# A change to a kernel

A Trainium2 kernel in Tile. Each change is traced through the code before it is run; then its result is given, and at the end why.

## The inputs

From the reference program:

~~~python
D_MODEL = 1024
BATCH = 1
SEQ = 256
DEPTH = 2
CONV_WIDTH = D_MODEL
CONV_K = 3
ATTN_GROUPS = ((128, 1), (512, 4), (2048, 16))
HEADS_PER_GROUP = 8
HEAD_DIM = 64
ATTN_BLK = 128
ATTN_OUT = HEADS_PER_GROUP * HEAD_DIM
ROPE_THETA = 10000.0
GMLP_WIDTH = D_MODEL
GMLP_GROUPS = 8
GMLP_GROUP_DIM = GMLP_WIDTH // GMLP_GROUPS
GMLP_CHUNK = 128
D_FF = ((-(-8 * D_MODEL // 3)) + 255) // 256 * 256
ALPHA = (2 * DEPTH) ** 0.25
BETA = (8 * DEPTH) ** -0.25
LN_EPS = 1e-5
GROUP_COL = HEADS_PER_GROUP * HEAD_DIM
SPLIT_SIZES = ([D_MODEL] * 3 + [CONV_WIDTH] * 3 + [GROUP_COL] * (3 * len(ATTN_GROUPS)) + [GMLP_WIDTH] * 2)
N_IN = sum(SPLIT_SIZES)
kernel_name = 'hybrid_conv_dilattn_gmlp_deepnorm'
_drawn_inputs = setup_inputs
def setup_inputs(seed: int = 0) -> dict:
    key = jax.random.key(seed)
    ks = jax.random.split(key, 24)
    f32 = jnp.float32
    def nrm(k, shape, fan_in, scale=1.0):
        return jax.random.normal(k, shape, f32) * (scale * fan_in ** -0.5)
    col_scale = np.ones((N_IN,), np.float32)
    off = 3 * D_MODEL + 3 * CONV_WIDTH
    for g in range(len(ATTN_GROUPS)):
        vs = off + (3 * g + 2) * GROUP_COL
        col_scale[vs:vs + GROUP_COL] = BETA
    x = jax.random.normal(ks[0], (BATCH, SEQ, D_MODEL), f32)
    offset = jax.random.randint(ks[1], (BATCH, 1), 0, 4096, dtype=jnp.int32)
    positions = (offset + jnp.arange(SEQ, dtype=jnp.int32)[None, :]).astype(jnp.int32)
    return {
        'x': x,
        'positions': positions,
        'w_in': nrm(ks[2], (DEPTH, D_MODEL, N_IN), D_MODEL) * jnp.asarray(col_scale),
        'conv_w': nrm(ks[3], (DEPTH, CONV_K, CONV_WIDTH), CONV_K),
        'gmlp_ln_g': 1.0 + 0.02 * jax.random.normal(ks[4], (DEPTH, GMLP_WIDTH), f32),
        'gmlp_ln_b': 0.02 * jax.random.normal(ks[5], (DEPTH, GMLP_WIDTH), f32),
        'w_s': nrm(ks[6], (DEPTH, GMLP_GROUPS, GMLP_CHUNK, GMLP_CHUNK), GMLP_CHUNK),
        'b_s': 1.0 + 0.1 * jax.random.normal(ks[7], (DEPTH, GMLP_GROUPS, GMLP_CHUNK), f32),
        'p_a': nrm(ks[8], (DEPTH, CONV_WIDTH, D_MODEL), CONV_WIDTH, BETA),
        'p_b': nrm(ks[9], (DEPTH, ATTN_OUT, D_MODEL), ATTN_OUT, BETA),
        'p_c': nrm(ks[10], (DEPTH, GMLP_WIDTH, D_MODEL), GMLP_WIDTH, BETA),
        'w_o': nrm(ks[11], (DEPTH, D_MODEL, D_MODEL), D_MODEL, BETA),
        'ln1_g': 1.0 + 0.02 * jax.random.normal(ks[12], (DEPTH, D_MODEL), f32),
        'ln1_b': 0.02 * jax.random.normal(ks[13], (DEPTH, D_MODEL), f32),
        'w_gate': nrm(ks[14], (DEPTH, D_MODEL, D_FF), D_MODEL),
        'w_up': nrm(ks[15], (DEPTH, D_MODEL, D_FF), D_MODEL, BETA),
        'w_down': nrm(ks[16], (DEPTH, D_FF, D_MODEL), D_FF, BETA),
        'ln2_g': 1.0 + 0.02 * jax.random.normal(ks[17], (DEPTH, D_MODEL), f32),
        'ln2_b': 0.02 * jax.random.normal(ks[18], (DEPTH, D_MODEL), f32),
    }
def setup_inputs(seed=0):
    import zlib
    import numpy as np
    out = dict(_drawn_inputs(seed))
    spreads = {}
    factors = {'gmlp_ln_g': 50.831, 'gmlp_ln_b': 48.495, 'b_s': 6.37, 'p_b': 4.326}
    for name, (base, spread) in spreads.items():
        noise = np.random.default_rng([zlib.crc32(name.encode()), seed]).standard_normal(out[name].shape)
        drawn = base * np.exp(spread * noise) if base else spread * noise
        out[name] = __import__('jax').numpy.asarray(drawn.astype(out[name].dtype))
    for name, factor in factors.items():
        out[name] = (out[name] * factor).astype(out[name].dtype)
    return out
~~~

## The kernel

This version passes the check below.

~~~python
import math
from collections import deque
from contextlib import ExitStack
import numpy as np
import concourse.bass as bass
import concourse.tile as tile
from concourse import mybir
from concourse._compat import with_exitstack
F32 = mybir.dt.float32
F32R = mybir.dt.float32r
I32 = mybir.dt.int32
AF = mybir.ActivationFunctionType
OP = mybir.AluOpType
D = 1024
S = 256
DEPTH = 2
HD = 64
NH = 8
NG = 3
DIL = (1, 4, 16)
GCOL = NH * HD
DFF = 2816
N_IN = 12800
OFF_GATE = 0
OFF_B = 3 * D
OFF_C = 4 * D
OFF_H = 5 * D
OFF_ATT = 6 * D
OFF_U = OFF_ATT + 9 * GCOL
OFF_V = OFF_U + D
ALPHA = (2 * DEPTH) ** 0.25
EPS = 1e-5
NEG = -1.0e30
MAGIC = 12582912.0
PIECE = 512
RAW = 3
NS = 72
SPARE = 11
TICK = 1300
CALM = 8
LOW = 4
HIGH = 8
TOP = 10
WAIT = 5
PACE = 0.4
C_ID = 0
C_FREQ = 128
C_SGN = C_FREQ + 1
C_TRI = C_SGN + 1
C_M = C_TRI + 128
C_N = C_M + 2 * 512
TWO_PI = 2 * math.pi
PI_PARTS = (6.283203125, -1.7818063497543335e-05, 2.4308402678243113e-10)
PI_REST = -1.7817820655182004e-05
T20 = (0.053710938, -0.00010341406, 3.8022847e-09)
T9 = (0.4873047, 2.6166439e-05, 9.111355e-09)
def constants():
    c = np.zeros((128, C_N), np.float32)
    i = np.arange(128)
    c[:, C_ID:C_ID + 128] = np.eye(128)
    tok = np.arange(S).reshape(128, 2).T.reshape(-1)
    for t in range(2):
        own = slice(t * 128, (t + 1) * 128)
        m = C_M + t * 512
        for g, (keys, n) in enumerate(((slice(0, S), S), (own, 128), (own, 128))):
            dist = tok[own, None] - tok[None, keys]
            ok = (dist >= 0) & (dist % DIL[g] == 0) & (dist <= 128 * DIL[g])
            c[:, m:m + n] = np.where(ok, 0.0, NEG)
            m += n
    c[:, C_TRI:C_TRI + 128] = i[:, None] <= i[None, :]
    c[:, C_FREQ] = (10000.0 ** (-(i % 32) / 32.0)).astype(np.float32)
    c[:, C_SGN] = np.where(i % 64 < 32, -1.0, 1.0)
    return c
@with_exitstack
def trunk(ctx: ExitStack, tc: tile.TileContext, a, out):
    nc = tc.nc
    V = nc.vector
    PS = bass.MemoryType.PSUM
    cp = ctx.enter_context(tc.tile_pool(name="cp", bufs=1))
    wp = ctx.enter_context(tc.tile_pool(name="wp", bufs=RAW))
    sl = ctx.enter_context(tc.tile_pool(name="sl", bufs=NS))
    tp = ctx.enter_context(tc.tile_pool(name="tp", bufs=2))
    pa = ctx.enter_context(tc.tile_pool(name="pa", bufs=4, space=PS))
    pt = ctx.enter_context(tc.tile_pool(name="pt", bufs=4, space=PS))
    ctx.enter_context(tc.manual_schedule())
    live = [0]
    def flat(name, dt=F32):
        live[0] += 1
        assert live[0] <= NS, name
        return sl.tile([128, 512], dt, tag="slot", name=name)
    def slot(name, dt=F32):
        return flat(name, dt).rearrange("p (b s) -> p b s", b=2)
    def free(n=1):
        live[0] -= n
    def small(name, shape, bufs=2):
        return tp.tile(list(shape), F32, tag=name, name=name, bufs=bufs)
    def acc():
        return pa.tile([128, 512], F32, tag="acc", name="acc")
    def trp():
        return pt.tile([128, 512], F32, tag="trp", name="trp")
    con = cp.tile([128, C_N], F32, name="con")
    ident = con[:, C_ID:C_ID + 128]
    xt = cp.tile([128, 2, D], F32, name="xt")
    xh = cp.tile([128, 8, S], F32R, name="xh")
    xl = cp.tile([128, 8, S], F32R, name="xl")
    cos = cp.tile([128, S], F32, name="cos")
    sin = cp.tile([128, S], F32, name="sin")
    eps = cp.tile([128, 1], F32, name="eps")
    half_pi = cp.tile([128, 1], F32, name="half_pi")
    cnt = dict(loaded=0, split=0, made=0, front=0, hold=3, calm=0)
    panels = []
    class Panel:
        def __init__(self, src, kc, nw):
            self.src, self.kc, self.nw = src, kc, nw
            self.n = kc * nw // PIECE
            self.h, self.l = [], []
        def load(self, parts=1, between=lambda: None):
            self.raw = wp.tile([128, 2048], F32, tag="raw", name="raw")
            raw = self.raw[:, :self.kc * self.nw].rearrange("p (k n) -> p k n", k=self.kc)
            src = self.src.rearrange("(k p) n -> p k n", p=128)
            n = self.kc // parts
            for i in range(0, self.kc, n):
                nc.sync.dma_start(raw[:, i:i + n], src[:, i:i + n])
                if i == 0:
                    between()
        def piece(self):
            r = self.raw[:, len(self.h) * PIECE:(len(self.h) + 1) * PIECE]
            h, l = flat("wh", F32R), flat("wl", F32R)
            split(h, l, r)
            self.h.append(h)
            self.l.append(l)
        def at(self, k, c, n):
            i, o = divmod(k * self.nw + c, PIECE)
            while len(self.h) <= i:
                piece()
            cnt["front"] = max(cnt["front"], self.first + i + 1)
            return self.h[i][:, o:o + n], self.l[i][:, o:o + n]
    def split(h, l, src):
        nc.scalar.activation(h, src, AF.Copy)
        V.tensor_tensor(l, src, h.bitcast(F32), op=OP.subtract)
    def load_to(n, *x):
        while cnt["loaded"] < min(n, len(panels)):
            panels[cnt["loaded"]].load(*x)
            cnt["loaded"] += 1
    def piece():
        p = panels[cnt["split"]]
        load_to(cnt["split"] + 1)
        p.piece()
        cnt["made"] += 1
        if len(p.h) == p.n:
            cnt["split"] += 1
            load_to(cnt["split"] + RAW)
    def used(n=1):
        free(2 * n)
    hooks = deque()
    slow = deque()
    timed = []
    clock = [0, 0, 0]
    def soon(n, f):
        timed.append((clock[1] + n, f))
    def tick():
        clock[1] += 1
        loaded = False
        while timed and timed[0][0] <= clock[1]:
            timed.pop(0)[1]()
            loaded = True
        if hooks:
            hooks.popleft()()
        clock[2] += PACE if slow else 0
        if clock[2] >= 1:
            clock[2] -= 1
            slow.popleft()()
            loaded = True
        lead = cnt["made"] - cnt["front"]
        if clock[1] <= cnt["calm"] and lead >= CALM:
            n = 0
        elif lead < LOW:
            n = 2
        elif loaded:
            n = 1 if lead < HIGH else 0
        elif slow:
            n = 2 if lead < TOP else 1
        else:
            n = 1 + (clock[1] % 2 and not hooks)
        for _ in range(n):
            if cnt["made"] != cnt["hold"] and cnt["split"] < len(panels) and live[0] + 2 + SPARE <= NS:
                piece()
    def spend(ns):
        clock[0] += ns
        if clock[0] >= TICK:
            clock[0] -= TICK
            tick()
    def mm3(o, hl, rhs_h, rhs_l, first, last):
        nc.tensor.matmul(o, lhsT=hl[0], rhs=rhs_h, start=first, stop=False)
        nc.tensor.matmul(o, lhsT=hl[0], rhs=rhs_l, start=False, stop=False)
        nc.tensor.matmul(o, lhsT=hl[1], rhs=rhs_h, start=False, stop=last)
    def feat(p, rhs):
        ps = acc()
        for b in range(2):
            for k in range(p.kc):
                mm3(ps[:, b * S:(b + 1) * S], p.at(k, b * 128, 128), *rhs(k), k == 0, k == p.kc - 1)
                if b == 1 and k % 2 == 1:
                    used()
                if b == 0 or k < p.kc - 1:
                    spend(327)
        spend(327)
        return ps.rearrange("p (b s) -> p b s", b=2)
    def toks(ps, lhs, p, k, c, n, first, last):
        h, l = p.at(k, c, n)
        nc.tensor.matmul(ps, lhsT=lhs[0], rhs=h, start=first, stop=False)
        nc.tensor.matmul(ps, lhsT=lhs[0], rhs=l, start=False, stop=False)
        nc.tensor.matmul(ps, lhsT=lhs[1], rhs=h, start=False, stop=last)
        if not last:
            spend(1.28 * n)
    def xf(k):
        return xh[:, k, :], xl[:, k, :]
    def by_residue(x):
        if len(x.shape) == 2:
            return x.rearrange("p (q m) -> p m q", m=2)
        return x.rearrange("p b (q m) -> p b m q", m=2)
    def xres(k, t):
        return by_residue(xh[:, k, :])[:, t], by_residue(xl[:, k, :])[:, t]
    def xtok(k, t):
        c = slice(t * 128, (t + 1) * 128)
        return xh[:, k, c], xl[:, k, c]
    def ytok(y, k, t):
        c = slice(t * 128, (t + 1) * 128)
        return y[k // 2][0][:, k % 2, c], y[k // 2][1][:, k % 2, c]
    def to_features(t, q):
        ps = trp()
        for k in range(4):
            nc.tensor.transpose(ps[:, k * 128:(k + 1) * 128], xt[:, t, (4 * q + k) * 128:(4 * q + k + 1) * 128], ident)
        c = (slice(None), slice(4 * q, 4 * q + 4), slice(t * 128, (t + 1) * 128))
        split(xh[c], xl[c], ps.rearrange("p (k s) -> p k s", k=4))
    def load_gb(g, b, dma=nc.gpsimd.dma_start):
        gb = []
        for v in (g, b):
            for h in range(2):
                s = flat("gb")
                dma(s, v[h * 512:(h + 1) * 512].partition_broadcast(128))
                gb.append(s)
        return gb
    def norm(src, stats, gb, done=lambda h: None):
        mv = small("mv", (128, 2))
        V.bn_aggr(mv, stats.rearrange("p a b -> p (a b)"))
        sd = small("sd", (128, 4))
        mean = mv[:, 0:1]
        nc.scalar.activation(sd[:, 0:1], mv[:, 1:2], AF.Sqrt, bias=eps)
        V.tensor_scalar(sd[:, 3:4], mv[:, 1:2], EPS, None, op0=OP.add)
        V.scalar_tensor_tensor(src[0], src[0], mean, gb[0], op0=OP.subtract, op1=OP.mult)
        V.reciprocal(sd[:, 1:2], sd[:, 0:1])
        V.scalar_tensor_tensor(sd[:, 2:3], sd[:, 1:2], sd[:, 3:4], sd[:, 1:2], op0=OP.mult, op1=OP.mult)
        V.tensor_scalar(sd[:, 3:4], sd[:, 2:3], -0.5, 1.5, op0=OP.mult, op1=OP.add)
        V.tensor_tensor(sd[:, 0:1], sd[:, 3:4], sd[:, 1:2], op=OP.mult)
        V.scalar_tensor_tensor(src[0], src[0], sd[:, 0:1], gb[2], op0=OP.mult, op1=OP.add)
        done(0)
        V.scalar_tensor_tensor(src[1], src[1], mean, gb[1], op0=OP.subtract, op1=OP.mult)
        V.scalar_tensor_tensor(src[1], src[1], sd[:, 0:1], gb[3], op0=OP.mult, op1=OP.add)
        done(1)
    def x_half(t, h):
        return xt[:, t, h * 512:(h + 1) * 512]
    x_st = {}
    def resid(t, h, ps):
        V.scalar_tensor_tensor(x_half(t, h), x_half(t, h), ALPHA, ps, op0=OP.mult, op1=OP.add)
        if h == 0:
            x_st[t] = small("xst", (128, 2, 6))
        V.bn_stats(x_st[t][:, h, :], x_half(t, h))
    rope = {}
    def rope_load():
        hooks.append(lambda: nc.sync.dma_start(con, a["con"]))
        rope["pos"] = flat("pos").bitcast(I32)[:, :S]
        hooks.append(lambda: nc.sync.dma_start(rope["pos"], a["positions"][0].partition_broadcast(128)))
    def rope_tables():
        pos = rope["pos"]
        T = [slot(f"rt{i}") for i in range(3)]
        todo = []
        class Later:
            def __getattr__(self, name):
                return lambda *x, **y: todo.append((getattr(nc.vector, name), x, y))
        V = Later()
        ang, n3, n2, fr, w = [T[i // 2][:, i % 2, :] for i in range(5)]
        def rnd(o, i, s):
            V.tensor_scalar(o, i, s, MAGIC, op0=OP.mult, op1=OP.add)
            V.tensor_scalar(o, o, MAGIC, None, op0=OP.subtract)
        def less(o, n, s):
            V.scalar_tensor_tensor(o, n, -s, o, op0=OP.mult, op1=OP.add)
        V.tensor_copy(ang.rearrange("p (m q) -> p m q", m=2), by_residue(pos))
        V.tensor_scalar(ang, ang, con[:, C_FREQ:C_FREQ + 1], None, op0=OP.mult)
        rnd(n3, ang, 2.0 ** -20)
        less(ang, n3, 2.0 ** 20)
        rnd(n2, ang, 2.0 ** -9)
        less(ang, n2, 2.0 ** 9)
        rnd(w, ang, 1.0 / TWO_PI)
        for s in PI_PARTS:
            less(ang, w, s)
        def turns(o, n, parts):
            V.tensor_scalar(o, n, parts[0], None, op0=OP.mult)
            rnd(w, o, 1.0)
            V.tensor_tensor(o, o, w, op=OP.subtract)
            for s in parts[1:]:
                V.scalar_tensor_tensor(o, n, s, o, op0=OP.mult, op1=OP.add)
        turns(fr, n3, T20)
        turns(sin, n2, T9)
        V.tensor_tensor(fr, fr, sin, op=OP.add)
        rnd(w, fr, 1.0)
        V.tensor_tensor(fr, fr, w, op=OP.subtract)
        V.scalar_tensor_tensor(ang, fr, TWO_PI, ang, op0=OP.mult, op1=OP.add)
        rnd(w, ang, 1.0 / TWO_PI)
        less(ang, w, PI_PARTS[0])
        less(ang, w, PI_REST)
        V.tensor_scalar(ang, ang, 3.1415925, -3.1415925, op0=OP.min, op1=OP.max)
        todo.append((nc.scalar.activation, (sin, ang, AF.Sin), {}))
        V.tensor_scalar(sin, sin, con[:, C_SGN:C_SGN + 1], None, op0=OP.mult)
        V.scalar_tensor_tensor(w, ang, -1.0, ang, op0=OP.mult, op1=OP.min)
        todo.append((nc.scalar.activation, (cos, w, AF.Sin), dict(bias=half_pi)))
        for i in range(0, len(todo), 2):
            def two(i=i):
                for f, x, y in todo[i:i + 2]:
                    f(*x, **y)
            hooks.append(two)
        hooks.append(lambda: free(4))
        for t in range(2):
            hooks.append(lambda t=t: nc.sync.dma_start(xt[:, t, :], a["x"][0, t * 128:(t + 1) * 128, :]))
    def layer(L, steps):
        first, final = L == 0, L == DEPTH - 1
        w_in = a["w_in"][L]
        st = {}
        def win(c, n=256, k=8, k0=0):
            return Panel(w_in[k0 * 128:(k0 + k) * 128, c:c + n], k, n)
        def half(w, kh, nh):
            return Panel(w[kh * 512:(kh + 1) * 512, nh * 512:(nh + 1) * 512], 4, 512)
        def params():
            def dma(*x):
                if first:
                    hooks.append(lambda: nc.sync.dma_start(*x))
                else:
                    nc.gpsimd.dma_start(*x)
            st["gb"] = load_gb(a["gmlp_ln_g"][L], a["gmlp_ln_b"][L], dma)
            ws = [flat(f"ws{q}").rearrange("p (g j) -> p g j", g=4) for q in range(2)]
            for q in range(2):
                dma(ws[q], a["w_s"][L][:, 4 * q:4 * q + 4])
            st["bs"] = [flat(f"bs{q}") for q in range(2)]
            for q in range(2):
                dma(st["bs"][q], a["b_s"][L][4 * q:4 * q + 4].rearrange("g i -> (g i)").partition_broadcast(128))
            st["cw"] = small("cw", (128, 3, 8))
            dma(st["cw"], a["conv_w"][L])
            st["wsT"] = ws
            def spatial(q):
                V.tensor_tensor(ws[q], ws[q], con[:, None, C_TRI:C_TRI + 128].to_broadcast([128, 4, 128]), op=OP.mult)
            st["later"] = [lambda: spatial(0), lambda: spatial(1)]
        def turn_x(t, wait):
            cnt["calm"] = clock[1] + wait + 2
            hooks.extend([lambda: None] * wait + [lambda q=q: to_features(t, q) for q in range(2)])
        v_t = {}
        def gv(P):
            sts = [small("gst", (128, 2, 6)) for t in range(2)]
            def done(t, nh, ps):
                v_t[t, nh] = flat(f"gv{t}{nh}")
                nc.scalar.activation(v_t[t, nh], ps, AF.Gelu)
                V.bn_stats(sts[t][:, nh, :], v_t[t, nh])
                if nh == 1:
                    norm([v_t[t, h] for h in range(2)], sts[t], st["gb"])
                spend(656)
            def part(ps, t, nh, kh):
                for k in range(4 * kh, 4 * kh + 4):
                    toks(ps, xtok(k, t), P[2 * nh + kh], k % 4, 0, 512, k == 0, k == 7)
                    if t:
                        used()
            if first:
                for nh in range(2):
                    ps = [acc(), acc()]
                    for k in range(8):
                        if nh == 0 and k < 6:
                            x_part(k + 2)
                            piece()
                            cnt["hold"] = cnt["made"] if k < 5 else None
                        for t in range(2):
                            toks(ps[t], xtok(k, t), P[2 * nh + k // 4], k % 4, 0, 512, k == 0, k == 7)
                        used()
                    for t in range(2):
                        done(t, nh, ps[t])
            else:
                for t in range(2):
                    for nh in range(2):
                        ps = acc()
                        for kh in range(2):
                            part(ps, t, nh, kh)
                        done(t, nh, ps)
                        if t == nh == 0:
                            turn_x(1, 2)
            free(4)
            if first:
                rope_tables()
            for f in st["later"]:
                hooks.extend([lambda: None] * 3 + [f])
        c = OFF_V
        steps.append(([win(c + nh * 512, 512, 4, k0) for nh in range(2) for k0 in (0, 4)], gv))
        va = {}
        def av(g):
            def f(P):
                ps = [acc(), acc()]
                for k in range(8):
                    for t in range(2):
                        toks(ps[t], xres(k, t), P[k // 4], k % 4, 0, 512, k == 0, k == 7)
                    used()
                for t in range(2):
                    va[g, t] = flat(f"va{g}{t}")
                    nc.scalar.activation(va[g, t], ps[t], AF.Copy)
                    spend(656)
            return f
        for g in range(NG):
            c = OFF_ATT + (3 * g + 2) * GCOL
            steps.append(([win(c, 512, 4, 0), win(c, 512, 4, 4)], av(g)))
        qk = {}
        def stack(hf, w, r):
            up, dn = slice(0, 64), slice(64, 128)
            kh = None
            if w:
                kh = slot("kh", F32R)
                nc.scalar.activation(kh, r, AF.Copy)
            for i, (own, other) in enumerate(((up, dn), (dn, up))):
                s = slot("stack", F32R)
                if w:
                    nc.scalar.activation(s[other], r[own], AF.Copy)
                    V.tensor_tensor(s[own], r[own], kh[own].bitcast(F32), op=OP.subtract)
                else:
                    nc.scalar.activation(s[own], r[own], AF.Copy)
                    V.tensor_tensor(s[other], r[own], s[own].bitcast(F32), op=OP.subtract)
                qk[hf, "s", w, i] = s
            qk[hf, "kh"] = kh
            free()
        def rot(hf, g, w):
            def f(P):
                ps = feat(P[0], xf)
                r, sw = slot(f"qk{hf}{g}{w}"), slot("sw")
                nc.scalar.activation(r.rearrange("p b (m q) -> p b m q", m=2), by_residue(ps), AF.Copy)
                for o, i in ((0, 32), (32, 0), (64, 96), (96, 64)):
                    nc.sync.dma_start(sw[o:o + 32], r[i:i + 32])
                qk[hf, g, w] = r
                def turned():
                    V.tensor_tensor(r, r, cos[:, None, :].to_broadcast([128, 2, S]), op=OP.mult)
                    V.tensor_tensor(sw, sw, sin[:, None, :].to_broadcast([128, 2, S]), op=OP.mult)
                    V.tensor_tensor(r, r, sw, op=OP.add)
                    free()
                    if g == 0:
                        stack(hf, w, r)
                soon(8, turned)
                if w == 1 and g == NG - 1:
                    soon(12, lambda: attend(hf))
            return f
        yb = {}
        def attend(hf):
            state = {}
            def scores(b):
                own = [slice(t * 128, (t + 1) * 128) for t in range(2)]
                rows = [slice(0, 64), slice(64, 128)]
                both = [(t, r) for t in range(2) for r in range(2)]
                ps = {i: trp() for i in both}
                for t, r in both:
                    q, k = qk[hf, "s", 0, r], qk[hf, "s", 1, r]
                    nc.tensor.matmul(ps[t, r][:, :S], lhsT=q[:, b, own[t]], rhs=k[:, b, :], start=True, stop=False)
                for t, r in both:
                    q, k, d = qk[hf, "s", 0, r], qk[hf, "kh"], rows[r]
                    nc.tensor.matmul(ps[t, r][:, :S], lhsT=q[d, b, own[t]], rhs=k[d, b, :], start=False, stop=True)
                for t in range(2):
                    for g in range(1, NG):
                        for r, d in enumerate(rows):
                            q, k = qk[hf, g, 0], qk[hf, g, 1]
                            nc.tensor.matmul(ps[t, r][:, (g + 1) * 128:(g + 2) * 128], lhsT=q[d, b, own[t]], rhs=k[d, b, own[t]], start=True, stop=True)
                for t, r in both:
                    p = flat("p")
                    ml = small("ml", (128, 4), 8)
                    V.tensor_tensor_reduce(p, ps[t, r], con[:, C_M + t * 512:C_M + (t + 1) * 512], -0.125, 3.0e38, OP.add, OP.min, ml[:, 0:1])
                    nc.scalar.activation(p, p, AF.Exp, bias=ml[:, 0:1], scale=-1.0, accum_out=ml[:, 1:2])
                    state["p", b, t, r] = (p, ml)
            def normal(b, t):
                for r in range(2):
                    p, ml = state["p", b, t, r]
                    V.reciprocal(ml[:, 2:3], ml[:, 1:2])
                    V.tensor_scalar(p, p, ml[:, 2:3], None, op0=OP.mult)
            def turn(b, t):
                for r in range(2):
                    p = state["p", b, t, r][0]
                    pT = state["t", b, t, r] = flat("pT")
                    ps = trp()
                    for i in range(4):
                        nc.tensor.transpose(ps[:, i * 128:(i + 1) * 128], p[:, i * 128:(i + 1) * 128], ident)
                    nc.scalar.activation(pT, ps, AF.Copy)
                    free()
            def pv(b):
                o = acc()
                for t in range(2):
                    for i, (g, kt) in enumerate(((0, 0), (0, 1), (1, t), (2, t))):
                        for r in range(2):
                            h = 4 * hf + 2 * b + r
                            nc.tensor.matmul(o[64 * r:64 * r + 64, t * 128:(t + 1) * 128], lhsT=va[g, kt][:, h * 64:(h + 1) * 64],
                                             rhs=state["t", b, t, r][:, i * 128:(i + 1) * 128], start=(i == 0), stop=(i == 3))
                free(4)
                if b == 0:
                    yb[hf] = (slot(f"ybh{hf}", F32R), slot(f"ybl{hf}", F32R))
                split(by_residue(yb[hf][0][:, b, :]), by_residue(yb[hf][1][:, b, :]),
                      o[:, :S].rearrange("p (m q) -> p m q", m=2))
                if b == 1:
                    free(15 if hf else 9)
                    st["attended"] = hf + 1
            def go(*fs):
                slow.append(lambda: [f(*x) for f, *x in fs])
            go((scores, 0))
            go()
            go((normal, 0, 0))
            go((normal, 0, 1))
            go((scores, 1))
            go((turn, 0, 0))
            go((normal, 1, 0), (turn, 0, 1))
            go((normal, 1, 1))
            go((pv, 0))
            go((turn, 1, 0))
            go((turn, 1, 1))
            go()
            go((pv, 1))
        for hf in range(2):
            for g in range(NG):
                for w in range(2):
                    steps.append(([win(OFF_ATT + (3 * g + w) * GCOL + hf * 256)], rot(hf, g, w)))
        ya = {}
        def conv(j, which):
            def f(P):
                ps = feat(P[0], xf)
                cw = st["cw"]
                if which == 0:
                    st["c"] = slot("cc")
                    nc.scalar.activation(st["c"], ps, AF.Copy)
                elif which == 1:
                    z = st["c"]
                    y = st["y"] = slot("cy")
                    V.tensor_tensor(z, z, ps, op=OP.mult)
                    for i in (2, 1, 0):
                        for b in range(2):
                            w, n = cw[:, i, 2 * j + b:2 * j + b + 1], 2 - i
                            if n == 0:
                                V.tensor_scalar(y[:, b, :], z[:, b, :], w, None, op0=OP.mult)
                            else:
                                V.scalar_tensor_tensor(y[:, b, n:], z[:, b, :S - n], w, y[:, b, n:], op0=OP.mult, op1=OP.add)
                    free()
                else:
                    y = st["y"]
                    V.tensor_tensor(y, y, ps, op=OP.mult)
                    ya[j] = (slot(f"yah{j}", F32R), slot(f"yal{j}", F32R))
                    split(ya[j][0], ya[j][1], y)
                    free()
            return f
        for j in range(4):
            for i, c in enumerate((OFF_C, OFF_H, OFF_B)):
                steps.append(([win(c + j * 256)], conv(j, i)))
        yc = {}
        def gu(j):
            def f(P):
                sp = acc()
                for b in range(2):
                    g = 2 * j + b
                    for n in range(2):
                        vv = v_t[n, g // 4][:, (g % 4) * 128:(g % 4 + 1) * 128]
                        nc.tensor.matmul(sp[:, (2 * b + n) * 128:(2 * b + n + 1) * 128], lhsT=vv, rhs=st["wsT"][g // 4][:, g % 4, :], start=True, stop=True)
                s = slot("sp")
                for b in range(2):
                    g = 2 * j + b
                    V.tensor_tensor(s[:, b, :].rearrange("p (n i) -> p n i", n=2),
                                    sp[:, b * 256:(b + 1) * 256].rearrange("p (n i) -> p n i", n=2),
                                    st["bs"][g // 4][:, None, (g % 4) * 128:(g % 4 + 1) * 128].to_broadcast([128, 2, 128]), op=OP.add)
                ps = feat(P[0], xf)
                u = slot("u")
                nc.scalar.activation(u, ps, AF.Gelu)
                V.tensor_tensor(u, u, s, op=OP.mult)
                yc[j] = (slot(f"ych{j}", F32R), slot(f"ycl{j}", F32R))
                split(yc[j][0], yc[j][1], u)
                free(2)
                if j == 3:
                    free(8)
            return f
        for j in range(4):
            steps.append(([win(OFF_U + j * 256)], gu(j)))
        mT = {}
        def gate(j, i):
            def f(P):
                ps = feat(P[0], xf)
                s = st["g", i] = slot(f"sg{i}")
                nc.scalar.activation(s, ps, AF.Sigmoid)
            return f
        def branch(j, i, y):
            def f(P):
                while i == 1 and st.get("attended") != 2:
                    slow.popleft()()
                ps = feat(P[0], lambda k: (y[k // 2][0][:, k % 2, :], y[k // 2][1][:, k % 2, :]))
                s = st["g", i]
                V.tensor_tensor(s, s, ps, op=OP.mult)
                if i:
                    m = st["g", 0]
                    V.tensor_tensor(m, m, s, op=OP.add)
                    free()
                if i == 2:
                    mT[j] = (slot(f"mh{j}", F32R), slot(f"ml{j}", F32R))
                    split(mT[j][0], mT[j][1], st["g", 0])
                    free()
                if j == 3:
                    free((8, 4, 8)[i])
                    if i == 0:
                        st["gb"] = load_gb(a["ln1_g"][L], a["ln1_b"][L])
            return f
        for j in range(4):
            n = slice(j * 256, (j + 1) * 256)
            for i in range(3):
                steps.append(([win(OFF_GATE + i * D + j * 256)], gate(j, i)))
            steps.append(([Panel(a["p_a"][L][:, n], 8, 256)], branch(j, 0, ya)))
            steps.append(([Panel(a["p_b"][L][:, n], 4, 256)], branch(j, 1, yb)))
            steps.append(([Panel(a["p_c"][L][:, n], 8, 256)], branch(j, 2, yc)))
        def wo(P):
            for t in range(2):
                for nh in range(2):
                    ps = acc()
                    for k in range(8):
                        toks(ps, ytok(mT, k, t), P[2 * nh + k // 4], k % 4, 0, 512, k == 0, k == 7)
                        if t:
                            used()
                    resid(t, nh, ps)
                    if nh == 0:
                        spend(656)
                norm([x_half(t, h) for h in range(2)], x_st[t], st["gb"])
                turn_x(t, WAIT)
                spend(656)
            free(12)
        steps.append(([half(a["w_o"][L], kh, nh) for nh in range(2) for kh in range(2)], wo))
        hT = {}
        def ff_first(P):
            for j in range(2):
                hT[j] = (slot(f"hh{j}", F32R), slot(f"hl{j}", F32R))
            for t in range(2):
                for j in range(2):
                    ps = acc()
                    for w in range(2):
                        for k in range(8):
                            toks(ps[:, w * 256:(w + 1) * 256], xtok(k, t), P[2 * j + w], k, 0, 256, k == 0, k == 7)
                            if t and k % 2 == 1:
                                used()
                        if w == 0:
                            spend(328)
                    s = flat("hs")[:, :256]
                    nc.scalar.activation(s, ps[:, :256], AF.Silu)
                    V.tensor_tensor(s, s, ps[:, 256:], op=OP.mult)
                    def turn_h(s=s, t=t, j=j):
                        pp = trp()
                        for b in range(2):
                            nc.tensor.transpose(pp[:, b * 128:(b + 1) * 128], s[:, b * 128:(b + 1) * 128], ident)
                        c = (slice(None), slice(None), slice(t * 128, (t + 1) * 128))
                        split(hT[j][0][c], hT[j][1][c], pp[:, :256].rearrange("p (b s) -> p b s", b=2))
                        free()
                    hooks.extend([lambda: None] * 2 + [turn_h])
                    spend(328)
        def ff_gate(j):
            def f(P):
                ps = feat(P[0], xf)
                s = st["s"] = slot("hs")
                nc.scalar.activation(s, ps, AF.Silu)
            return f
        def ff_up(j):
            def f(P):
                ps = feat(P[0], xf)
                s = st["s"]
                V.tensor_tensor(s, s, ps, op=OP.mult)
                hT[j] = (slot(f"hh{j}", F32R), slot(f"hl{j}", F32R))
                split(hT[j][0], hT[j][1], s)
                free()
            return f
        ff = [Panel(a[w][L][:, j * 256:(j + 1) * 256], 8, 256) for j in range(11) for w in ("w_gate", "w_up")]
        steps.append((ff[:4], ff_first))
        for j in range(2, 11):
            steps.append(([ff[2 * j]], ff_gate(j)))
            steps.append(([ff[2 * j + 1]], ff_up(j)))
        dn = {}
        def down(j):
            def f(P):
                for t in range(2):
                    for kk in range(2):
                        for nh in range(2):
                            if j == 0 and kk == 0:
                                dn[t, nh] = acc()
                            toks(dn[t, nh], ytok(hT, 2 * j + kk, t), P[0], kk, nh * 512, 512, j == 0 and kk == 0, False)
                            if t:
                                used()
                free(2)
                if j == 4:
                    st["gb"] = load_gb(a["ln2_g"][L], a["ln2_b"][L])
            return f
        def down_last(P):
            def done(t, h):
                if final:
                    nc.sync.dma_start(out.rearrange("b (t p) d -> (b p) t d", p=128)[:, t, h * 512:(h + 1) * 512], x_half(t, h))
            for t in range(2):
                for nh in range(2):
                    for j in range(LAST, 11):
                        for kk in range(2):
                            toks(dn[t, nh], ytok(hT, 2 * j + kk, t), P[j - LAST], kk, nh * 512, 512, False, j == 10 and kk == 1)
                            if t:
                                used()
                    resid(t, nh, dn[t, nh])
                    if nh == 0:
                        spend(656)
                norm([x_half(t, h) for h in range(2)], x_st[t], st["gb"], lambda h, t=t: done(t, h))
                if not final and t == 0:
                    turn_x(t, WAIT)
                spend(656)
            free(4 + 2 * (11 - LAST))
        LAST = 7
        dp = [Panel(a["w_down"][L][j * 256:(j + 1) * 256, :], 2, 1024) for j in range(11)]
        for j in range(LAST):
            steps.append(([dp[j]], down(j)))
        steps.append((dp[LAST:], down_last))
        return params
    steps, starts = [], {}
    for L in range(DEPTH):
        n = len(steps)
        starts[n] = layer(L, steps)
    for P, _ in steps:
        for p in P:
            p.first = panels[-1].first + panels[-1].n if panels else 0
            panels.append(p)
    x_raw = [flat("xT").rearrange("p (k s) -> p k s", k=2) for q in range(4)]
    xT = a["xT"].rearrange("(k p) s -> p k s", p=128)
    for k in range(2):
        nc.scalar.dma_start(x_raw[0][:, k], xT[:, k])
    load_to(1, 4)
    for q in range(1, 4):
        nc.scalar.dma_start(x_raw[q], xT[:, 2 * q:2 * q + 2])
    load_to(2, 4)
    load_to(RAW)
    def x_part(k):
        r = x_raw[k // 2][:, k % 2]
        if k == 0:
            V.tensor_copy(xh[:, k], r)
        else:
            nc.scalar.activation(xh[:, k], r, AF.Copy)
        V.tensor_tensor(xl[:, k], r, xh[:, k].bitcast(F32), op=OP.subtract)
        if k == 7:
            free(4)
    idle = small("idle", (128, 64), 1)
    V.memset(idle, 0.0)
    V.memset(eps, EPS)
    V.memset(half_pi, math.pi / 2)
    warm = trp()
    def busy(n):
        for _ in range(n):
            nc.tensor.matmul(warm[:64, :64], lhsT=idle, rhs=idle, start=True, stop=True)
    hooks.extend([lambda: None] * 4)
    starts[0]()
    rope_load()
    busy(22)
    for k in range(2):
        x_part(k)
        piece()
    piece()
    for i, (P, f) in enumerate(steps):
        if i and i in starts:
            starts[i]()
        f(P)
    assert not hooks and not slow and live[0] == 0, (len(hooks), live)
_INS = ['x', 'positions', 'w_in', 'conv_w', 'gmlp_ln_g', 'gmlp_ln_b', 'w_s', 'b_s', 'p_a', 'p_b', 'p_c', 'w_o',
        'ln1_g', 'ln1_b', 'w_gate', 'w_up', 'w_down', 'ln2_g', 'ln2_b']
def kernel(**inputs):
    import concourse.bacc as _bacc
    from concourse.bass_utils import run_bass_kernel_spmd as _run
    nc = _bacc.Bacc("TRN2", target_bir_lowering=False, num_devices=1)
    arrays, aps = {}, {}
    for name in _INS:
        arrays[f"in_{name}"] = np.ascontiguousarray(inputs[name])
    arrays["in_con"] = constants()
    arrays["in_xT"] = np.ascontiguousarray(np.asarray(inputs["x"])[0].T)
    arrays["in_w_s"] = np.ascontiguousarray(np.asarray(inputs["w_s"]).transpose(0, 3, 1, 2))
    arrays["in_conv_w"] = np.ascontiguousarray(np.asarray(inputs["conv_w"]).reshape(DEPTH, 3, 8, 128).transpose(0, 3, 1, 2))
    for name, v in arrays.items():
        aps[name[3:]] = nc.dram_tensor(name, v.shape, mybir.dt.from_np(v.dtype), kind="ExternalInput").ap()
    out = nc.dram_tensor("out", (1, S, D), F32, kind="ExternalOutput").ap()
    with tile.TileContext(nc) as tc:
        trunk(tc, aps, out)
    r = _run(nc, [arrays], core_ids=[0])
    return r.results[0]["out"]
~~~

## The check

Each version is built for the chip and then run in the instruction-level simulator with its race detector on. The run must end, and the outputs must be finite and agree with the reference within bounds. A version can fail by a data race, a semaphore race, a deadlock, NaN or inf, wrong values, a read of memory that it has not written, or a refusal by the build. The simulator fills memory that was never written with NaN and refuses most reads of bytes that still belong to an earlier tile. Tile gives a tile its slot at its first write; tiles of one tag take their slots in the order in which the code first writes them, while other ready work may be reordered; a deadlock over slots is found when the kernel is built.

## Change 1, to the kernel above

~~~diff
--- before.py
+++ after.py
@@ -212,6 +212,8 @@
         nc.tensor.matmul(ps, lhsT=lhs[1], rhs=h, start=False, stop=last)
         if not last:
             spend(1.28 * n)
+    def kick():
+        nc.tensor.matmul(trp()[:, :32], lhsT=ident, rhs=ident[:, :32], start=True, stop=True)
     def xf(k):
         return xh[:, k, :], xl[:, k, :]
     def by_residue(x):
@@ -267,7 +269,7 @@
         V.bn_stats(x_st[t][:, h, :], x_half(t, h))
     rope = {}
     def rope_load():
-        hooks.append(lambda: nc.sync.dma_start(con, a["con"]))
+        hooks.append(lambda: nc.sync.dma_start(con[:, :C_TRI], a["con"][:, :C_TRI]))
         rope["pos"] = flat("pos").bitcast(I32)[:, :S]
         hooks.append(lambda: nc.sync.dma_start(rope["pos"], a["positions"][0].partition_broadcast(128)))
     def rope_tables():
@@ -319,8 +321,6 @@
                     f(*x, **y)
             hooks.append(two)
         hooks.append(lambda: free(4))
-        for t in range(2):
-            hooks.append(lambda t=t: nc.sync.dma_start(xt[:, t, :], a["x"][0, t * 128:(t + 1) * 128, :]))
     def layer(L, steps):
         first, final = L == 0, L == DEPTH - 1
         w_in = a["w_in"][L]
@@ -330,24 +330,28 @@
         def half(w, kh, nh):
             return Panel(w[kh * 512:(kh + 1) * 512, nh * 512:(nh + 1) * 512], 4, 512)
         def params():
-            def dma(*x):
+            def queue(*x):
+                hooks.append(lambda: nc.sync.dma_start(*x))
+            st["gb"] = load_gb(a["gmlp_ln_g"][L], a["gmlp_ln_b"][L], queue if first else nc.gpsimd.dma_start)
+            def more():
+                ws = st["wsT"] = [flat(f"ws{q}").rearrange("p (g j) -> p g j", g=4) for q in range(2)]
+                st["bs"] = [flat(f"bs{q}") for q in range(2)]
+                st["cw"] = small("cw", (128, 3, 8))
+                dmas = [(st["cw"], a["conv_w"][L])]
                 if first:
-                    hooks.append(lambda: nc.sync.dma_start(*x))
-                else:
-                    nc.gpsimd.dma_start(*x)
-            st["gb"] = load_gb(a["gmlp_ln_g"][L], a["gmlp_ln_b"][L], dma)
-            ws = [flat(f"ws{q}").rearrange("p (g j) -> p g j", g=4) for q in range(2)]
-            for q in range(2):
-                dma(ws[q], a["w_s"][L][:, 4 * q:4 * q + 4])
-            st["bs"] = [flat(f"bs{q}") for q in range(2)]
-            for q in range(2):
-                dma(st["bs"][q], a["b_s"][L][4 * q:4 * q + 4].rearrange("g i -> (g i)").partition_broadcast(128))
-            st["cw"] = small("cw", (128, 3, 8))
-            dma(st["cw"], a["conv_w"][L])
-            st["wsT"] = ws
-            def spatial(q):
-                V.tensor_tensor(ws[q], ws[q], con[:, None, C_TRI:C_TRI + 128].to_broadcast([128, 4, 128]), op=OP.mult)
-            st["later"] = [lambda: spatial(0), lambda: spatial(1)]
+                    dmas.append((con[:, C_TRI:], a["con"][:, C_TRI:]))
+                for q in range(2):
+                    dmas.append((ws[q], a["w_s"][L][:, 4 * q:4 * q + 4]))
+                    dmas.append((st["bs"][q], a["b_s"][L][4 * q:4 * q + 4].rearrange("g i -> (g i)").partition_broadcast(128)))
+                if first:
+                    for t in range(2):
+                        dmas.append((xt[:, t, :], a["x"][0, t * 128:(t + 1) * 128, :]))
+                for x in dmas:
+                    hooks.append(lambda x=x: nc.sync.dma_start(*x))
+                    hooks.append(lambda: None)
+                for q in range(2):
+                    hooks.append(lambda q=q: V.tensor_tensor(ws[q], ws[q], con[:, None, C_TRI:C_TRI + 128].to_broadcast([128, 4, 128]), op=OP.mult))
+            st["later"] = more
         def turn_x(t, wait):
             cnt["calm"] = clock[1] + wait + 2
             hooks.extend([lambda: None] * wait + [lambda q=q: to_features(t, q) for q in range(2)])
@@ -391,8 +395,7 @@
             free(4)
             if first:
                 rope_tables()
-            for f in st["later"]:
-                hooks.extend([lambda: None] * 3 + [f])
+            hooks.append(st["later"])
         c = OFF_V
         steps.append(([win(c + nh * 512, 512, 4, k0) for nh in range(2) for k0 in (0, 4)], gv))
         va = {}
@@ -431,6 +434,8 @@
             free()
         def rot(hf, g, w):
             def f(P):
+                if hf == g == w == 0:
+                    kick()
                 ps = feat(P[0], xf)
                 r, sw = slot(f"qk{hf}{g}{w}"), slot("sw")
                 nc.scalar.activation(r.rearrange("p b (m q) -> p b m q", m=2), by_residue(ps), AF.Copy)
@@ -477,7 +482,7 @@
                 for r in range(2):
                     p, ml = state["p", b, t, r]
                     V.reciprocal(ml[:, 2:3], ml[:, 1:2])
-                    V.tensor_scalar(p, p, ml[:, 2:3], None, op0=OP.mult)
+                    nc.scalar.activation(p, p, AF.Copy, scale=ml[:, 2:3])
             def turn(b, t):
                 for r in range(2):
                     p = state["p", b, t, r][0]
@@ -510,6 +515,8 @@
             go((normal, 0, 0))
             go((normal, 0, 1))
             go((scores, 1))
+            go()
+            go()
             go((turn, 0, 0))
             go((normal, 1, 0), (turn, 0, 1))
             go((normal, 1, 1))
@@ -634,27 +641,27 @@
             for j in range(2):
                 hT[j] = (slot(f"hh{j}", F32R), slot(f"hl{j}", F32R))
             for t in range(2):
-                for j in range(2):
-                    ps = acc()
-                    for w in range(2):
-                        for k in range(8):
-                            toks(ps[:, w * 256:(w + 1) * 256], xtok(k, t), P[2 * j + w], k, 0, 256, k == 0, k == 7)
-                            if t and k % 2 == 1:
-                                used()
-                        if w == 0:
-                            spend(328)
-                    s = flat("hs")[:, :256]
-                    nc.scalar.activation(s, ps[:, :256], AF.Silu)
-                    V.tensor_tensor(s, s, ps[:, 256:], op=OP.mult)
-                    def turn_h(s=s, t=t, j=j):
-                        pp = trp()
-                        for b in range(2):
-                            nc.tensor.transpose(pp[:, b * 128:(b + 1) * 128], s[:, b * 128:(b + 1) * 128], ident)
-                        c = (slice(None), slice(None), slice(t * 128, (t + 1) * 128))
-                        split(hT[j][0][c], hT[j][1][c], pp[:, :256].rearrange("p (b s) -> p b s", b=2))
-                        free()
-                    hooks.extend([lambda: None] * 2 + [turn_h])
-                    spend(328)
+                ps = [acc(), acc()]
+                for w in range(2):
+                    for k in range(8):
+                        toks(ps[w], xtok(k, t), P[2 * w + k // 4], k % 4, 0, 512, k == 0, k == 7)
+                        if t:
+                            used()
+                    if w == 0:
+                        spend(656)
+                s = flat("hs")
+                nc.scalar.activation(s, ps[0], AF.Silu)
+                V.tensor_tensor(s, s, ps[1], op=OP.mult)
+                def turn_h(s=s, t=t):
+                    pp = trp()
+                    for b in range(4):
+                        nc.tensor.transpose(pp[:, b * 128:(b + 1) * 128], s[:, b * 128:(b + 1) * 128], ident)
+                    c = (slice(None), slice(None), slice(t * 128, (t + 1) * 128))
+                    for j in range(2):
+                        split(hT[j][0][c], hT[j][1][c], pp[:, j * 256:(j + 1) * 256].rearrange("p (b s) -> p b s", b=2))
+                    free()
+                hooks.extend([lambda: None] * 2 + [turn_h])
+                spend(656)
         def ff_gate(j):
             def f(P):
                 ps = feat(P[0], xf)
@@ -663,6 +670,8 @@
             return f
         def ff_up(j):
             def f(P):
+                if j == 2:
+                    kick()
                 ps = feat(P[0], xf)
                 s = st["s"]
                 V.tensor_tensor(s, s, ps, op=OP.mult)
@@ -670,11 +679,11 @@
                 split(hT[j][0], hT[j][1], s)
                 free()
             return f
-        ff = [Panel(a[w][L][:, j * 256:(j + 1) * 256], 8, 256) for j in range(11) for w in ("w_gate", "w_up")]
-        steps.append((ff[:4], ff_first))
+        ff = {(j, w): Panel(a[w][L][:, j * 256:(j + 1) * 256], 8, 256) for j in range(2, 11) for w in ("w_gate", "w_up")}
+        steps.append(([half(a[w][L], kh, 0) for w in ("w_gate", "w_up") for kh in range(2)], ff_first))
         for j in range(2, 11):
-            steps.append(([ff[2 * j]], ff_gate(j)))
-            steps.append(([ff[2 * j + 1]], ff_up(j)))
+            steps.append(([ff[j, "w_gate"]], ff_gate(j)))
+            steps.append(([ff[j, "w_up"]], ff_up(j)))
         dn = {}
         def down(j):
             def f(P):
~~~

### Trace

1. The hunks, in order:
- `kick()`: an fp32 matmul of `ident` into a fresh `trp` bank.
- `con` DMA cut to `[:, :C_TRI]`; the two `xt` hooks leave `rope_tables`.
- `params`: only `gb` is taken early. `more()` takes `ws`, `bs` and `cw`, then queues DMAs (the rest of `con`, and `xt`, in layer 0) and the triangle products.
- `gv` appends `st["later"]` as one hook.
- `rot(0,0,0)` and `ff_up(2)` call `kick`.
- `normal` scales `p` on ScalarE.
- Two empty `go()` entries.
- `ff_first`: four 4x512 panels, two `acc` banks per t, one `hs` per t, one four-block transpose. `ff` becomes a dict.

2. Hook timing in layer 0. Does every moved write precede its read? Before `gv` there are 4 empty hooks, 4 gb DMAs, con and pos: 10. Each tick pops one. `gv` spends about 32 times 656 ns, which at TICK 1300 is 16 ticks. The gb DMAs are out by tick 8, and `norm` comes at about 16. con's first part is out at tick 9 and pos at tick 10.

3. `rope_tables` holds 39 operations: 2 to start, 11 through PI_PARTS, 12 for the two `turns`, then 14 to the cosine. That gives 20 hooks, ticks 17 to 36. `free(4)` is near 37 and `more` near 38. They read `con` at C_FREQ=128 and C_SGN=129. C_TRI is 130, so `[:, :130]` covers both.

4. After `more`, with an empty hook between DMAs: cw 39, con tail 41, ws0 43, bs0 45, ws1 47, bs1 49, xt 51 and 53, triangle products 55 and 56. Three `av` steps take 24 ticks, to 40. Six rots at 4 ticks each end at about 64, and `soon(12, attend)` puts the first `scores` after 76. The masks start at C_M=258 and lie inside the tail written at 41. `conv` reads `cw` after tick 88, `gu` reads ws and bs after about 136, and `resid` reads `xt` in `wo`. Each margin is tens of ticks, so a one-tick error in these estimates changes nothing.

5. `con` tail bounds: width C_N-130 = 128+1024 on both sides. The two DMAs write disjoint columns, and `ident` readers touch 0:128. No column is read unwritten.

6. Closures: `st["wsT"]` and local `ws` in `more` are the same list; the spatial lambda binds q by default and reads `ws` of that call. `lambda x=x` binds each pair. `more` appends to `hooks` after `popleft`, which is legal on a deque. `small("cw")` has two buffers for two layers.

7. Layer 1: `turn_x(1, 2)` adds 4 hooks after the (0,0) block, with 12 ticks of `gv` left; `more` comes behind them. Its 5 DMAs and two products finish within about 15 ticks, inside the 24 of `av`. The masks remain from layer 0.

8. `kick` operands: fp32 both, K=128, M=128, N=32, output 128 partitions of one bank with `start=True`. `ident` was requested by DMA at tick 9 and the first kick is near 40. The bank is never read, so no partial data leaks. The tag has four banks; could it lock? `scores` takes four and reads all four in the same call, and each transpose bank is read in its own call. No bank stays held. An unread written bank also exists as `warm`, and nothing later depends on its contents.

9. `normal`: `nc.scalar.activation(p, p, AF.Copy, scale=ml[:, 2:3])`. The Trainium skill (ScalarE: Activation LUTs) allows scale as a [128,1] pointer and gives func(scale*in+bias), so this is p/l as before. `ml[:, 2:3]` is written by `V.reciprocal` just before, a cross-engine dependence on a tile that Tile tracks. The preceding ScalarE Exp writes both `p` and the accumulator column 1; both go through tracked tiles too. In place, same shape, SBUF. The later read in `turn` is the PE transpose of `p`, also tracked. Is a pointer scale with Copy refused? The skill says only that Copy gets special operand handling; it names no refusal. A small doubt remains.

10. Longer `slow` list: 15 entries per half, 30 in all; at PACE 0.4 that is 75 ticks, from 76 to about 151. `branch` i=1 drains with `while ... attended != 2`, and the last entry is `pv(1)`, which sets it, so the pop never meets an empty queue. `ml` has 8 buffers: four per `scores`, 8 per half. The next half's four first writes follow the previous half's last reads in queue order.

11. Slot count, limit 72. Late attention of half 1 overlapping `gu`: v 4, ws/bs 4, ya 8, yb 4, qk 9, va 6, pT up to 8, yc up to 8, s and u 2: at most 53, a sum of maxima not all met together. One `feat` needs 4 pieces, 8 slots: 61. Voluntary pieces stop at `live+2+SPARE <= NS`, so 61 after one. At `scores(1)` of half 1, in `conv`: 8+6+9+2+6+2+8 = 41, plus 8.

12. `more` adds 4 at once: at most 61+4 = 65, then 2 for va, while `used()` releases 2 per k. In layer 1 it follows `free(4)` of gb. The assert at 72 holds. At `scores(0)` of half 0, the base is 8+6+9+9, with 4 p and a few sw, also under the guard. A ws DMA waiting for a slot on SP waits only for users issued earlier, since `free` follows the last use; no cycle forms.

13. `ff_first` indices: P is gate kh0, gate kh1, up kh0, up kh1. `P[2*w + k//4]` with k=0 gives P[0], k=7 of w=1 gives P[3], row 3. `at(3, 0, 512)` gives divmod(1536, 512) = (3, 0), one whole piece. Panel n = 4*512/512 = 4, so 16 pieces; `used()` runs 16 times under t=1. Each bank carries one group: start at k=0, stop at k=7.

14. Is xh for t=1 ready in program order? `turn_x(1, 5)` adds 7 hooks. Before the t=1 `toks`, spends are 656 + 7*655 + 656 + 7*655 + 656 = about 11140 ns, at least 8 ticks. The second `to_features` is the seventh hook, so it precedes. The hooks of `turn_x(0)` were emptied in `wo` with the same margin of 8.

15. `turn_h`: s columns 0:512 are features 0:512; block b goes to pp columns b*128. For j=1, pp 256:512 goes to `hT[1][:, 0:2, t]`, features 256 to 511. `s` and `t` are bound by default. The frees: one `hs` taken and one freed per t. `hT[0]` and `hT[1]` are read only by `down`, 18 feats later.

16. Dict `ff`: keys (2..10, gate/up) match both `ff_gate` and `ff_up`. Panel order follows `steps`, so `first` stays consistent. Slot totals return to zero: `free(8)` in `gu` still matches v 4, ws 2, bs 2.

17. Weighing: no fault was followed to a failure. The riskiest new access is the read of late `con` masks and `ws`, closed by the hooks at ticks 41 to 56 ahead of the first `scores` after 76. The residual doubts are the pointer scale on Copy and the slot peak. The forecast is a pass.

Verdict before the run: it passes the check (chance of passing: 87 in 100).

### Result

The version passed the check.

## Why change 1 passed

A near version read memory that it had not written, or went out of bounds:

~~~text
RuntimeError: Attempt to read data for sbuf tensor con_75 (id: 6) accessed memory that's uninitialized
~~~

From that version to this one:

~~~diff
--- before.py
+++ after.py
@@ -214,5 +214,5 @@
             spend(1.28 * n)
     def kick():
-        nc.tensor.matmul(trp()[:, :32], lhsT=con[:, C_M:C_M + 128], rhs=con[:, C_M + 256:C_M + 288], start=True, stop=True)
+        nc.tensor.matmul(trp()[:, :32], lhsT=ident, rhs=ident[:, :32], start=True, stop=True)
     def xf(k):
         return xh[:, k, :], xl[:, k, :]
~~~

The easiest place to break is the first `kick()`, because this change splits the `con` load in two. `rope_load` now queues only `con[:, :C_TRI]`, columns 0 to 129, as the ninth hook of layer 0. The rest is queued by `more()`, behind the 20 hooks of `rope_tables` and its `free(4)`. By count, `more` runs at tick 38 and the tail DMA at tick 41.

`gv` and three `av` steps take about 40 ticks, so `if hf == g == w == 0: kick()` is emitted about one tick before that DMA. The kept line reads only `ident` and `ident[:, :32]`, columns 0 to 127, which were requested at tick 9.

The near version read `con[:, C_M:C_M + 128]` and `con[:, C_M + 256:C_M + 288]`, columns 258 to 385 and 514 to 545. No earlier instruction had written them, hence the message on `con_75`, uninitialized. It names no instruction, so blaming this first kick rests on the count. The deciding rule, from the checker's message and stated conditions, is that a plain matmul's read emitted before any write of its bytes fails. Dependency tracking cannot order it behind a later write.

The other tail readers, the triangle products at ticks 55 and 56 and the first `scores` after 76, follow the DMA.

On a chip. No chip run of this version is shown, and a pass in the simulator leaves that open.

The trace in hindsight. The forecast was right. Steps 2 to 5 and 8 decided it: the split at column 130, the tail at tick 41, and a kick near 40 that needs only `ident`. Recounting the 39 operations, the tail width of 1152, the 75 ticks of slow work, the slot sums 53 and 41, and the 11140 ns gives the same values. Step 17 ranked the masks and `ws` as riskiest, although the kick runs about one tick before the tail. The pass settles, for the build and simulator, that `AF.Copy` takes a pointer scale and that the slot assert holds. Step 12's peak left out the unguarded `piece()` in `at`, so its bound was partly an estimate.

To carry over. When one constant load is split and its tail deferred through a hook queue, count the ticks to the tail's DMA and compare them with every reader, including dummy matmuls whose result is never used.
